# A change to a kernel

A Trainium2 kernel in raw Bass. Each change is traced through the code before it is run; then its result is given, and at the end why.

## The inputs

From the reference program:

~~~python
D_MODEL = 1024
BATCH = 1
SEQ = 512
DEPTH = 2
D_MIX = D_MODEL
HG_HEADS = 4
HG_DK = 128
HG_DV = 128
HG_W = HG_HEADS * HG_DV
HG_CHUNK = 64
NSA_HEADS = 8
NSA_KV_HEADS = 2
NSA_DH = 64
NSA_G = NSA_HEADS // NSA_KV_HEADS
NSA_W = NSA_HEADS * NSA_DH
KV_W = NSA_KV_HEADS * NSA_DH
CMP_BLOCK = 32
CMP_STRIDE = 16
CMP_HIDDEN = 128
SLC_BLOCK = 64
SLC_TOPK = 16
SLC_Q_BLOCK = 64
WINDOW = 512
Q_BLOCK = 128
FORCE_SCORE = 1e4
ROPE_THETA = 500000.0
ROPE_DIM = NSA_DH // 4
PLE_DIM = 256
RMS_EPS = 1e-6
IN_SPLITS = (HG_W,) * 5 + (NSA_W,) + (KV_W,) * 6 + (3 * NSA_HEADS, NSA_W)
IN_COLS = 5 * HG_W + NSA_W + 6 * KV_W + 3 * NSA_HEADS + NSA_W
N_MIXERS = 3
MEM_LEN = 256
DA_HEADS = 8
DA_HEAD_DIM = 64
DA_QBLOCK = 128
ROPE_THETA_2 = 10000.0
POOL_WINDOWS = (2, 4, 8, 16)
POOL_GROUPS = len(POOL_WINDOWS)
POOL_GROUP_DIM = D_MODEL // POOL_GROUPS
RET_HEADS = 4
RET_QK_DIM = D_MODEL // RET_HEADS
RET_V_DIM = 2 * RET_QK_DIM
RET_CHUNK = 128
XA_HEADS = 4
D_FF = 2816
LN_EPS = 1e-5
def setup_inputs(seed=0):
    out = dict(first_inputs(seed))
    for name, value in second_inputs(seed + 1).items():
        if name != "x":
            out[name + "_2"] = value
    return out
def setup_inputs(seed=0):
    import zlib
    import numpy as np
    out = dict(_drawn_inputs(seed))
    spreads = {}
    factors = {'norm_g': 2.875,
     'hgrn_onorm_g': 6.525,
     'nsa_qnorm_g': 8.0,
     'nsa_knorm_g': 8.0,
     'cmp_pe': 6.379,
     'ple_norm_g': 7.566,
     'da_lam_k_2': 2.735,
     'da_subln_g_2': 23.909,
     'pool_b_2': 4.067,
     'pool_scale_2': 25.389}
    for name, (base, spread) in spreads.items():
        noise = np.random.default_rng([zlib.crc32(name.encode()), seed]).standard_normal(out[name].shape)
        drawn = base * np.exp(spread * noise) if base else spread * noise
        out[name] = __import__('jax').numpy.asarray(drawn.astype(out[name].dtype))
    for name, factor in factors.items():
        out[name] = (out[name] * factor).astype(out[name].dtype)
    return out
~~~

## The kernel

This version passes the check below. Parts that the changes do not touch are left out, as marked.

~~~python
from contextlib import ExitStack
import numpy as np
import concourse.bass as bass
from concourse import mybir
P = 128
T = 512
TT = T // P
D = 1024
KC = D // P
DEPTH = 2
NF = 22
MEM = 256
MT = MEM // P
NH = 8
NC = 31
NPROJ = 28
HQ, HF, HGO, HZ, NQ, NZ, KCM, VCM, KSL, KWN = 0, 4, 8, 12, 16, 20, 24, 25, 26, 27
KZ = (HF, HZ)
VG = 280
RING = 4
# ... lines 21 to 36 left out
COL1, NPRM1 = columns([("norm_g", DEPTH * KC), ("ple_g", DEPTH * KC), ("onorm", DEPTH), ("qn", DEPTH),
# ... lines 38 to 42 left out
CC, NCONST = columns([("mean", P), ("ident", P), ("block", P), ("e64", 32), ("e128", 32), ("rot", P)])
COUNTS = {
    "sumsq": dict(sq=KC, s2=KC - 2),
    "rms": dict(stat=1, act_stat=1, var=1, v=KC, xh=KC, xl=KC),
    "ln": dict(stat=2, act_stat=2, var=1, v=KC, xh=KC, xl=KC),
    "split": dict(xh=KC, xl=KC),
    "project": dict(slab=36, prod=22, took=16),
# ... lines 50 to 65 stand in the diff
    "xa": dict(qk=16, ex=16, mx=16, pn=16, tr=16, pt=16, pv=4, oe=8),
    "xa_rest": dict(slab=12, prod=8, took=5),
    "pool": dict(slab=12, prod=8, took=5, msplit=2, pl=KC, plp=4, r=KC, sq=KC, s2=KC - 2, plt=4),
}
def plan():
# ... lines 71 to 87 left out
    for kind, layer, which in order:
        add = dict(COUNTS[kind])
# ... lines 90 to 96 left out
        before = stages[-1]["kind"] if stages else None
        stages.append(dict(kind=kind, layer=layer, which=which, before=before, pooled=before == "pool",
                           own_sq=before in ("sumsq", "pg", "pool"), **now))
# ... lines 100 to 120 left out
def program(nc, x_t, slabs, prm1, prm2, consts, rot2, rope, masks, cmp_tab, spread, causal, w1, pp_w, p_t,
            pool_w, mem_t, positions, out):
    f32, f32r, bf16, i32 = mybir.dt.float32, mybir.dt.float32r, mybir.dt.bfloat16, mybir.dt.int32
    A, F, AX = mybir.AluOpType, mybir.ActivationFunctionType, mybir.AxisListType.X
# ... lines 125 to 128 left out
    with ctx:
        def keep(name, shape, dt=f32):
            return ctx.enter_context(nc.sbuf_tensor(name, shape, dt))
# ... lines 132 to 140 left out
        causal_b = keep("causal_b", [P, P], bf16)
        sg = keep("sg", [P, 2, T])
        with nc.sbuf_tensor("w1v", [P, 16, P], f32) as w1v:
            pass
        tb = keep("tb", [P, 2, T])
# ... lines 146 to 152 stand in the diff
        lbt = keep("lbt", [P, 4, 4])
        lam = keep("lam", [P, 4])
        def views(specs):
            made = []
            with ExitStack() as scope:
                for name, shape, dt in specs:
                    made.append(scope.enter_context(nc.sbuf_tensor(name, shape, dt)))
            return made
        with nc.sbuf_tensor("x_room", [P, 2 * KC * T], f32):
            pass
        (kk_k, kk_v, blocks_k, blocks_v, _, hidk, hidv) = views([
            ("kk_k", [P, 2, T], f32), ("kk_v", [P, 2, T], f32), ("blocks_k", [P, 16, 2 * NC], f32),
# ... lines 165 to 172 stand in the diff
            ("rop", [P, 2, T], f32), ("msk", [P, 7 + 1, P], i32), ("cmt", [P, 2, TT, 32], f32),
            ("side", [P, 16, P], f32), ("spr", [16, 6 * P], f32)])
        (dq, dk, dkz, dv, drop, dspr) = views([
            ("dq", [P, KC, T], f32), ("dk", [P, KC, T], f32), ("dkz", [P, 2, KC, T], f32), ("dv", [P, TT, D], f32),
            ("drop", [P, 2, T], f32), ("dspr", [16, 8 * P], f32)])
# ... lines 178 to 189 left out
        bank = [ctx.enter_context(nc.psum_tensor(f"bank{i}", [P, T], f32)) for i in range(8)]
        mean_m = cst[:, CC["mean"]:CC["mean"] + P]
        ident = cst[:, CC["ident"]:CC["ident"] + P]
        block_m = cst[:, CC["block"]:CC["block"] + P]
        rot_m = cst[:, CC["rot"]:CC["rot"] + P]
# ... lines 195 to 197 left out
        def par(col, name, i=0, n=1):
            return prm[:, col[name] + i:col[name] + i + n]
        raw_in = [sem(f"raw_in{i}") for i in range(RING)]
        w_high, w_low = sem("w_high"), sem("w_low")
        prod = sem("prod")
        took_a, took_v = sem("took_a"), sem("took_v")
# ... lines 204 to 206 left out
        S = {k: sem("s_" + k) for k in total if k not in ("slab", "prod", "took")}
# ... lines 208 to 210 left out
        def _(sp):
# ... lines 212 to 216 left out
            for ap, src in ((rop[:], rope), (msk[:], masks), (cmt[:], cmp_tab), (spr[:], spread[:, 0:6 * P]),
                            (side[:], w1[0, 0])):
                sp.dma_start(ap, src).then_inc(params_in, 16)
            with sp.Fori(1, n_slabs // RING) as i:
                for n in range(RING):
                    sp.wait_ge(w_low, i * RING + (n - RING + 1))
# ... lines 223 to 230 left out
        def _(pool):
            def low(n, i=None):
                pool.wait_ge(w_high, n + 1 if i is None else i * RING + (n + 1))
                nc.gpsimd.tensor_tensor(wl[:, n % RING, :], raw[:, n % RING, :], wh[:, n % RING, :], A.subtract
                                        ).then_inc(w_low, 1)
            def lows(first, count):
                with pool.Fori(0, count // RING) as i:
                    for n in range(RING):
                        low(first + n, i)
                for n in range(count // RING * RING, count):
                    low(first + n)
            def norm(st):
                for c in range(KC):
# ... lines 244 to 253 stand in the diff
                        nc.gpsimd.tensor_tensor(ml[:], xm[:], mh[:], A.subtract).then_inc(S["msplit"], 1)
                    lows(st["slab"] + RING, min(after["slab"] + RING, n_slabs) - st["slab"] - RING)
        @blk.tensor
        def _(pe):
# ... lines 258 to 263 left out
            def pair(slab, kind, act_h, act_l, w, waits, extra=None):
# ... lines 265 to 271 left out
            def products(st, slab, ticket, step, pairs, split_base, act_h=xh, act_l=xl, w=T):
                pe.wait_ge(took_a, ticket)
                pe.wait_ge(took_v, ticket)
                if split_base is not None:
                    pe.wait_ge(S["xl"], split_base + 1)
                def two(i):
                    for j in range(2):
                        pe.wait_ge(w_low, i * 4 + (slab + 2 * j + 2))
                        if ticket + j > 0:
                            pe.wait_ge(took_a, i * 2 + (ticket + j - 1))
# ... lines 282 to 398 left out
            def group_stats(st, n, name, spread_m):
                for j in range(n):
                    pe.wait_ge(S["gsq"], st["gsq"] + j + 1)
                    nc.tensor.matmul(bank[0][0:16, :], group_m(name, j), sq[:, j % 2, :], start=(j == 0),
                                     stop=(j == n - 1)).then_inc(S["gst"], 1)
                pe.wait_ge(S["grs"], st["grs"] + 1)
                for j in range(n):
                    if j >= 2:
                        pe.wait_ge(S["gused"], st["gused"] + j - 1)
                    nc.tensor.matmul(bank[2 + j % 2][:], spread_m[:, j * P:(j + 1) * P], s1[0:16, :],
                                     start=True, stop=True).then_inc(S["gbc"], 1)
            def rotate(st, chunks, sem_name, base, b0):
                for j, ap in enumerate(chunks):
                    if sem_name:
                        pe.wait_ge(S[sem_name], base + j + 1)
                    if j >= 2:
                        pe.wait_ge(S["roped"], st["roped"] + j - 1)
                    nc.tensor.matmul(bank[b0 + j % 2][:], rot_m, ap, start=True, stop=True).then_inc(S["rot"], 1)
# ... lines 417 to 445 stand in the diff
                    pe.wait_ge(S["pn"], st["pn"] + g + 1)
                    if g >= 2:
                        pe.wait_ge(S["pt"], st["pt"] + g - 1)
                    for k in range(dst_tiles(t)):
                        last = nc.tensor.transpose(bank[4 + t % 2][:, k * P:(k + 1) * P], src(t, k), ident)
# ... lines 451 to 456 left out
                    nc.tensor.matmul(bank[t][:, 0:w], q[:, t * P:w], k[:, 0:w], start=True, stop=False)
                    nc.tensor.matmul(bank[t][:, t * P:w], ident_b[:], causal_b[:], start=False,
                                     stop=True).then_inc(S["qk"], 1)
            def causal_cols(buf, t, k):
# ... lines 461 to 468 stand in the diff
                def values_unit(u):
                    hd, br = u // 2, u % 2
                    o = bank[6 + (hd // 2) % 2][64 * (hd % 2):64 * (hd % 2) + 64, :]
# ... lines 472 to 477 left out
                    for k in range(TT):
                        col = 128 * br + 64 * (hd // 4)
                        last = nc.tensor.matmul(o[:, k * P:T], vgt[:, k, col:col + 64], ptt[:, u % 2, k, k * P:T],
                                                start=False, stop=(br == 1 and k == TT - 1))
                    last.then_inc(S["pv"], 1)
                score_unit(0)
# ... lines 484 to 489 stand in the diff
                values_unit(2 * NH - 1)
            def w_out(st):
                products(st, st["slab"], st["took"], st["prod"], 4, st["xl"] - KC)
            def pg(st):
                pe.wait_ge(took_a, st["took"])
                pe.wait_ge(took_v, st["took"])
                pe.wait_ge(side_in, 16 * (3 + 3 * st["layer"]))
# ... lines 497 to 505 left out
                for j in range(4):
                    pe.wait_ge(w_low, st["slab"] + 2 * j + 2)
                    if j >= 2:
                        pe.wait_ge(took_v, st["took"] + j - 1)
                        pe.wait_ge(took_a, st["took"] + j - 1)
# ... lines 511 to 518 left out
            def ffn_in(st):
# ... lines 520 to 542 left out
                        a, b = tile_of(st["slab"] + k, o)
# ... lines 544 to 546 left out
            def da_project(st):
# ... lines 548 to 550 left out
            def da_rope(st):
                pe.wait_ge(took_a, st["took"])
                pe.wait_ge(took_v, st["took"])
                pe.wait_ge(S["dp_v"], st["dp_v"])
                nc.tensor.matmul(bank[4][:, 0:2], mean_m, lam[:, 0:2], start=True, stop=True).then_inc(S["dp_p"], 1)
                rotate(st, [dq[:, j, :] for j in range(KC)] + [dk[:, j, :] for j in range(KC)], None, 0, 0)
            def da(st):
# ... lines 558 to 561 left out
                def turn(hd):
                    transposes(st, hd, lambda t, k: causal_cols(dpa[:, 1, :], t, k), lambda t: t + 1)
# ... lines 564 to 634 left out
            does = dict(rms=rms, ln=rms, project=project, compress=compress, hgrn=hgrn, nsa_prep=nsa_prep,
                        cmp_att=cmp_att, nsa=nsa, w_out=w_out, pg=pg, ffn_in=ffn_in, ffn_out=ffn_out,
                        da_project=da_project, da_rope=da_rope, da=da, xa_project=xa_project,
# ... lines 638 to 643 left out
        def _(act):
            step = Steps(act, act_steps)
            table = nc.scalar.preload_act_table
# ... lines 647 to 742 left out
                copy_tiles(st["slab"], st["prod"], 4, TT, vt[:], T)
                copy_tiles(st["slab"] + 4, st["prod"] + 4, 0, TT, vgt[:], VG)
                copy_pairs(st, st["slab"] + 8, st["took"] + 2, st["prod"] + 8, 14, proj)
            def compress(st):
                act.wait_ge(took_a, st["took"])
                act.wait_ge(took_v, st["took"])
                for g in range(2):
                    src = proj[64 * g:64 * g + 64, VCM, :]
# ... lines 751 to 774 left out
            def group_squares(st, chunks):
                for j, ap in enumerate(chunks):
                    if j >= 2:
                        act.wait_ge(S["gst"], st["gst"] + j - 1)
                    nc.scalar.activation(sq[:, j % 2, :], ap, F.Square).then_inc(S["gsq"], 1)
            def hgrn(st):
                nc.scalar.activation(lbt[:, 0, :], lbt[:, 2, :], F.Sigmoid).then_inc(S["lvl_a"], 1)
                nc.scalar.activation(lbt[:, 1, :], lbt[:, 2, :], F.Sigmoid, scale=-1.0).then_inc(S["lvl_a"], 1)
# ... lines 783 to 785 left out
                nc.scalar.activation(hk[:], proj[:, HF:HF + 4, :], F.Sigmoid, scale=-1.0).then_inc(S["lvl_a"], 1)
                nc.scalar.activation(proj[:, HF:HF + 4, :], proj[:, HF:HF + 4, :], F.Sigmoid).then_inc(S["lvl_a"], 1)
                hidden(st)
                act.dma_start(side[:], pp_w[st["layer"]]).then_inc(side_in, 16)
                for hd in range(4):
                    act.wait_ge(S["lvl_p"], st["lvl_p"] + 4 * (LEVELS - 2) + hd + 1)
                    nc.scalar.copy(ax[:, hd, 0:P], bank[hd][:, 0:P]).then_inc(S["lvl_a"], 1)
                    nc.scalar.copy(ax[:, hd, 640:768], bank[hd][:, P:2 * P]).then_inc(S["lvl_a"], 1)
                for hd in range(4):
                    act.wait_ge(S["lvl_p"], st["lvl_p"] + 4 * (LEVELS - 1) + hd + 1)
                    nc.scalar.copy(ax[:, hd, P:640], bank[hd][:]).then_inc(S["lvl_a"], 1)
                for hd in range(4):
                    act.wait_ge(S["hpv"], st["hpv"] + hd + 1)
                    if hd >= 2:
                        act.wait_ge(S["gst"], st["gst"] + hd - 1)
                    nc.scalar.activation(sq[:, hd % 2, :], bank[4 + hd][:], F.Square).then_inc(S["gsq"], 1)
                act.dma_start(pin[:, 0:2, :], p_t[st["layer"]]).then_inc(side_in, 16)
                group_rstd(st)
            def nsa_prep(st):
# ... lines 805 to 822 stand in the diff
                                     scale=scale, accum_out=small[:, 2, unit % 2, t:t + 1]).then_inc(S["ex"], 1)
            def transposed(st, unit, t, dst, k):
                act.wait_ge(S["tr"], st["tr"] + 4 * unit + t + 1)
                nc.scalar.copy(dst, bank[4 + t % 2][:, 0:k * P].rearrange("p (k t) -> p k t", k=k)
# ... lines 827 to 830 left out
            def nsa(st):
# ... lines 832 to 845 left out
            def w_out(st):
# ... lines 847 to 851 left out
            def pg(st):
# ... lines 853 to 867 left out
            def ffn_in(st):
# ... lines 869 to 900 left out
            def da_project(st):
# ... lines 902 to 904 left out
                    copy_tiles(st["slab"] + 16 + 4 * half, st["prod"] + 8 + 4 * half, 4 - 4 * half, TT,
                               dv[:, :, 512 * half:512 * half + 512], T)
            def da(st):
# ... lines 908 to 912 left out
                def turn(hd, t):
                    transposed(st, hd, t, dpt[:, hd % 2, 0:t + 1, t * P:(t + 1) * P], t + 1)
# ... lines 915 to 940 left out
                    copy_tiles(st["slab"] + 16 + 4 * half, st["prod"] + 8 + 4 * half, 4 * (1 - half), MT,
                               xv[:, :, 512 * half:512 * half + 512], T)
# ... lines 943 to 957 left out
            def pool_mix(st):
                with act.Fori(0, 2) as i:
                    for j in range(2):
# ... lines 961 to 963 left out
                        for o in range(2):
                            nc.scalar.copy(flat(xk[:, bass.ds(i * 4 + 2 * j + o, 1), :]), bank[2 * j + o][:, 0:MEM]
                                           ).then_inc(took_v if o else took_a, 1)
# ... lines 967 to 971 left out
                for t in range(MT):
                    nc.scalar.copy(xv[:, t, 0:T], bank[4 + t][:]).then_inc(took_v if t else took_a, 1)
# ... lines 974 to 977 left out
                copy_tiles(st["slab"] + 8, st["prod"] + 4, 4, MT, xv[:, :, T:2 * T], T)
            act.wait_ge(loaded, 16 * 4)
            for n in range(RING):
# ... lines 981 to 987 stand in the diff
                if st["kind"] in does:
                    if st["kind"] == "ln" and (st["layer"], st["which"]) == (1, 0):
                        act.dma_start(xm[:], mem_t).then_inc(mem_in, 16)
# ... lines 991 to 996 left out
        def _(dve):
            step = Steps(dve, dve_steps)
            V = nc.vector
            def cat(ap, n):
                return ap.rearrange("p (m o) -> p m o", o=1).broadcast_to([P, ap.shape[1], n])
# ... lines 1002 to 1009 left out
            def add_squares(st, c, sem_, value):
                dve.wait_ge(sem_, value)
                if c < KC - 2:
                    V.tensor_tensor(s2[:], s2[:], sq[:, c % 2, :], A.add).then_inc(S["s2"], 1)
# ... lines 1014 to 1022 left out
            def norm(st):
# ... lines 1024 to 1044 left out
                for c in range(KC):
                    if ln:
# ... lines 1047 to 1052 left out
                        src = sg[:, c % 2, :]
                    else:
                        g = par(COL1, "norm_g" if st["which"] == 0 else "ple_g", st["layer"] * KC + c)
                        src = h[:, c, :]
# ... lines 1057 to 1068 left out
            def copy_pairs(step0, pairs, dst, w=T):
                with dve.Fori(0, pairs // 2) as i:
                    for j in range(2):
                        dve.wait_ge(prod, i * 2 + (step0 + j + 1))
                        V.tensor_copy(flat(dst[:, bass.ds(i * 4 + 2 * j + 1, 1), :]), bank[2 * j + 1][:, 0:w]
                                      ).then_inc(took_v, 1)
            def copy_tiles(step0, banks, tiles, dst, w):
# ... lines 1076 to 1080 left out
                last.then_inc(took_v, 1)
            def project(st):
                copy_tiles(st["prod"], 4, TT, vt[:], T)
                copy_tiles(st["prod"] + 4, 0, TT, vgt[:], VG)
                copy_pairs(st["prod"] + 8, 14, proj)
            def compress(st):
# ... lines 1087 to 1092 stand in the diff
                    V.tensor_copy(kk_k[64:P, g, 0:T - 1], src[:, 1:T]).then_inc(S["cmp_v"], 1)
                for b, (kk, x) in enumerate(((kk_k, blocks_k), (kk_v, blocks_v))):
                    if b:
                        dve.wait_ge(S["cmp_a"], st["cmp_a"] + 4)
# ... lines 1097 to 1109 left out
            def compressed(st, part):
# ... lines 1111 to 1115 left out
                elif part == 1:
                    dve.wait_ge(S["cmp_p"], done["cmp_p"] + 5)
                    V.tensor_scalar(ksm[:, 1, 0:n], bank[4][:, 0:n], RMS_EPS, None, A.add).then_inc(S["cmp_v"], 1)
                else:
# ... lines 1120 to 1127 stand in the diff
                V.tensor_scalar(s2[0:16, :], bank[0][0:16, :], eps, None, A.add).then_inc(S["gvar"], 1)
                dve.wait_ge(S["gvar"], st["gvar"] + 1)
                dve.wait_ge(S["gact"], st["gact"] + 1)
                newton(sg[0:16, 0, :], s2[0:16, :], sg[0:16, 1, :], s1[0:16, :]).then_inc(S["grs"], 1)
            def hgrn(st):
                dve.wait_ge(S["lvl_a"], st["lvl_a"] + LA - 2)
                for lv in range(LEVELS):
                    if lv in (4, 6, 7):
                        compressed(st, (4, 6, 7).index(lv))
                    for hd in range(4):
# ... lines 1138 to 1164 left out
                        V.tensor_tensor(kv, kv, cat(odd, m), A.mult).then_inc(S["lvl_v"], 1)
                dve.wait_ge(S["lvl_a"], st["lvl_a"] + LA)
                group_rstd(st, 4, RMS_EPS)
                for hd in range(4):
                    dve.wait_ge(S["gbc"], st["gbc"] + hd + 1)
                    y = tb[:, hd % 2, :]
                    step(V.scalar_tensor_tensor(out=y, in0=bank[4 + hd][:], scalar=par(COL1, "onorm", st["layer"]),
# ... lines 1172 to 1181 stand in the diff
                chunks = [NQ + j for j in range(4)] + [KSL, KWN]
                for j, c in enumerate(chunks):
                    dve.wait_ge(S["gbc"], st["gbc"] + j + 1)
                    g = par(COL1, "qn", st["layer"]) if j < 4 else par(COL1, "kn", st["layer"] * 3 + j - 3)
# ... lines 1186 to 1235 stand in the diff
                    step(V.tensor_reduce(small[:, 0, u % 2, t:t + 1], bank[t][:, 0:w(t)], AX, A.max))
                    V.tensor_scalar(small[:, 1, u % 2, t:t + 1], small[:, 0, u % 2, t:t + 1], -scale, None, A.mult
                                    ).then_inc(S["mx"], 1)
            def causal_buf(buf, t):
                at = P * (t * (t + 1) // 2)
                return buf[:, at:at + (t + 1) * P]
            def nsa(st):
# ... lines 1243 to 1278 left out
            def w_out(st):
# ... lines 1280 to 1289 left out
            def pg(st):
# ... lines 1291 to 1301 left out
            def ffn_in(st):
# ... lines 1303 to 1309 left out
            def da_prep(st):
# ... lines 1311 to 1321 left out
                src = ang
                for p in parts:
                    step(V.scalar_tensor_tensor(out=r, in0=k, scalar=-float(p), in1=src, op0=A.mult, op1=A.add))
                    src = r
# ... lines 1326 to 1332 left out
            def da_project(st):
                copy_pairs(st["prod"], 4, dq)
                copy_pairs(st["prod"] + 4, 4, dk)
                for half in range(2):
                    copy_tiles(st["prod"] + 8 + 4 * half, 4 - 4 * half, TT, dv[:, :, 512 * half:512 * half + 512], T)
# ... lines 1338 to 1357 stand in the diff
                    V.tensor_copy(dq[:, hd, :], bank[6 + hd % 2][:]).then_inc(S["oe"], 1)
                for hd in range(NH):
                    maxima(st, 2 * hd, 0.125, lambda t: (t + 1) * P)
                    if hd == 0:
# ... lines 1362 to 1373 left out
                    for t in range(TT):
                        p0, p1 = causal_buf(dpa[:, 0, :], t), causal_buf(dpa[:, 1, :], t)
                        V.scalar_tensor_tensor(out=p1, in0=p1, scalar=small[:, 3, 1, t:t + 1], in1=p0, op0=A.mult,
                                               op1=A.add).then_inc(S["pn"], 1)
# ... lines 1378 to 1380 left out
            def da_norm(st):
                dve.wait_ge(S["oe"], st["oe"])
                group_rstd(st, NH, LN_EPS)
                for j in range(NH):
                    dve.wait_ge(S["gbc"], st["gbc"] + j + 1)
# ... lines 1386 to 1396 left out
                    copy_tiles(st["prod"] + 8 + 4 * half, 4 * (1 - half), MT, xv[:, :, 512 * half:512 * half + 512], T)
            def xa_rest(st):
                copy_pairs(st["prod"], 4, xq)
                copy_tiles(st["prod"] + 4, 4, MT, xv[:, :, T:2 * T], T)
# ... lines 1401 to 1417 left out
            def pool_mix(st):
                clear_sums(True)
                for c in range(KC):
                    g = c // 2
                    src, x = h[:, c, :], h[:, c, :]
                    for k in range(g + 1):
# ... lines 1424 to 1427 left out
                        src = dst
# ... lines 1429 to 1431 left out
                    V.tensor_tensor(pooled[:, c, 0:16], sg[:, 0, 0:16], x[:, 0:16], A.subtract).then_inc(S["pl"], 1)
                dve.wait_ge(S["pl"], st["pl"] + KC)
                for g in range(4):
# ... lines 1435 to 1444 left out
                    for o in range(2):
                        c = 2 * g + o
                        V.scalar_tensor_tensor(out=h[:, c, :], in0=h[:, c, :], scalar=ALPHA, in1=tb[:, o, :],
                                               op0=A.mult, op1=A.add).then_inc(S["r"], 1)
# ... lines 1449 to 1451 left out
                    for o in range(2):
                        add_squares(st, 2 * g + o, S["sq"], st["sq"] + 2 * g + o + 1)
            dve.wait_ge(loaded, 16 * 4)
            V.tensor_copy(causal_b[:], tb[:, 0, 0:P]).then_inc(consts_made, 1)
            V.tensor_copy(ident_b[:], ident).then_inc(consts_made, 1)
# ... lines 1457 to 1463 stand in the diff
                if st["kind"] in does:
                    does[st["kind"]](st)
def shape_constants():
    eye = np.eye(P, dtype=np.float32)
# ... lines 1468 to 1484 left out
    rope = np.zeros((P, 2, T), np.float32)
# ... lines 1486 to 1494 left out
    seen = (np.arange(32)[None, None, :] * 16 + 31 <= tok)
# ... lines 1496 to 1503 left out
    return dict(consts=consts, rope=rope, masks=masks, cmp_tab=cmp_tab, spread=spread.reshape(16, 8 * P),
                causal=causal, rot2=rotation(32, 64), inv=inv2[np.arange(P) % 32][:, None],
                cnt=np.tile(cnt.reshape(1, 64), (P, 1)))
# ... lines 1507 to 1546 left out
        def memory(half=None):
# ... lines 1548 to 1613 left out
~~~

## The check

Each version is built for the chip and then run in the instruction-level simulator with its race detector on. The run must end, and the outputs must be finite and agree with the reference within bounds. A version can fail by a data race, a semaphore race, a deadlock, NaN or inf, wrong values, a read of memory that it has not written, or a refusal by the build. The simulator fills memory that was never written with NaN and refuses most reads of bytes that still belong to an earlier tile.

## Change 1, to the kernel above

~~~diff
--- before.py
+++ after.py
@@ -50,16 +50,17 @@
     "compress": dict(cmp_p=5, cmp_a=9, cmp_v=8),
     "hgrn": dict(lvl_v=4 * LEVELS, lvl_p=4 * LEVELS, lvl_a=LA + 12, gst=4, gsq=4, gvar=1, gact=1, grs=1,
                  gbc=4, gused=4, hpv=4),
-    "nsa_prep": dict(gst=6, gsq=6, gvar=1, gact=1, grs=1, gbc=6, gused=6, rot=6, roped=6),
-    "cmp_att": dict(ca_p=4, ca_v=8, ca_a=9, ca_t=4),
+    "nsa_prep": dict(gst=6, gsq=6, gvar=1, gact=1, grs=1, gbc=6, gused=6, rot=6, roped=6, xcos=6,
+                     zeroed=4, ca_p=1, ca_v=2, ca_a=2),
+    "cmp_att": dict(ca_a=2, ca_t=1),
     "nsa": dict(qk=64, ex=64, mx=64, pn=64, tr=64, pt=64, pv=16, oe=4),
     "w_out": dict(slab=8, prod=4, took=4, r=KC // 2, sq=KC // 2, s2=KC - 2),
     "pg": dict(slab=8, prod=4, took=4, r=KC, sq=KC, s2=KC - 2),
     "ffn_in": dict(slab=2 * NF, prod=NF, took=NF, hh=NF, hv=NF, hl=NF),
     "ffn_out": dict(slab=NF, prod=NF - TAIL + 4, took=4, r=KC // 2, sq=KC // 2, s2=KC - 2),
-    "da_project": dict(slab=24, prod=16, took=10),
+    "da_project": dict(slab=24, prod=16, took=10, zeroed=2),
     "da_prep": dict(dp_v=3, dp_a=3, dp_p=1),
-    "da_rope": dict(rot=16, roped=16),
+    "da_rope": dict(rot=16, roped=16, xcos=16),
     "da": dict(qk=64, ex=64, mx=64, pn=32, tr=32, pt=32, pv=8, oe=8),
     "da_norm": dict(gst=8, gsq=8, gvar=1, gact=1, grs=1, gbc=8, gused=8),
     "xa_project": dict(slab=24, prod=16, took=10, msplit=2),
@@ -146,7 +147,7 @@
         sq = keep("sq", [P, 2, T])
         s1 = keep("s1", [P, T])
         s2 = keep("s2", [P, T])
-        kc = keep("kc", [P, 2, NC])
+        kc = keep("kc", [P, 2, 32])
         vc = keep("vc", [P, 2, 64])
         small = keep("small", [P, 4, 2, 4])
         ksm = keep("ksm", [P, 3, 64])
@@ -165,8 +166,8 @@
             ("blocks_v", [P, 16, 2 * NC], f32), ("gap", [P, 12 * T + 1024 - 4 * T - 64 * NC], f32), ("hidk", [P, 64], f32),
                                                ("hidv", [P, 2, 4, 32], f32)])
         (hk, ad, ax) = views([("hk", [P, 4, T], f32), ("ad", [P, 4, T], f32), ("ax", [P, 4, 768], f32)])
-        (pa, ptt, pct, cp) = views([("pa", [P, 2, 1280], f32), ("ptt", [P, 2, TT, T], f32),
-                                    ("pct", [P, 2, T], f32), ("cp", [P, NH, 32], f32)])
+        (pa, ptt, pct) = views([("pa", [P, 2, 1280], f32), ("ptt", [P, 2, TT, T], f32),
+                                    ("pct", [P, 2, T], f32)])
         xh, xl = keep("xh", [P, KC, T], f32r), keep("xl", [P, KC, T], f32r)
         (proj, vt, vgt, rop, msk, cmt, side, spr) = views([
             ("proj", [P, NPROJ, T], f32), ("vt", [P, TT, T], f32), ("vgt", [P, TT, VG], f32),
@@ -244,10 +245,41 @@
                     pool.wait_ge(S["xh"], st["xh"] + c + 1)
                     nc.gpsimd.tensor_tensor(xl[:, c, :], h[:, c, :] if st["kind"] == "ln" else tb[:, c % 2, :],
                                             xh[:, c, :], A.subtract).then_inc(S["xl"], 1)
+            def cosines(st, n, ready, x, table):
+                for j in range(n):
+                    if ready:
+                        pool.wait_ge(S[ready], st[ready] + j + 1)
+                    if j >= 2:
+                        pool.wait_ge(S["roped"], st["roped"] + j - 1)
+                    nc.gpsimd.tensor_tensor(sq[:, j % 2, :], x(j), table[:, 0, :], A.mult).then_inc(S["xcos"], 1)
+            def nsa_prep(st):
+                pool.wait_ge(S["gused"], st["gused"])
+                pool.wait_ge(w_low, st["slab"] + RING)
+                for n in range(4):
+                    half, z = n // 2, KZ[n % 2]
+                    nc.gpsimd.memset(proj[64 - 64 * half:P - 64 * half, z + half:z + 4:2, :], 0.0
+                                     ).then_inc(S["zeroed"], 1)
+                    pool.wait_ge(S["zeroed"], st["zeroed"] + n + 1)
+                cosines(st, 6, "gused", lambda j: proj[:, (NQ, NQ + 1, NQ + 2, NQ + 3, KSL, KWN)[j], :], rop)
+            def da_rope(st):
+                pool.wait_ge(took_a, st["took"])
+                pool.wait_ge(took_v, st["took"])
+                cosines(st, 2 * KC, None, lambda j: (dq if j < KC else dk)[:, j % KC, :], drop)
             lows(0, RING)
             for st, after in zip(stages, stages[1:] + [total]):
                 if st["kind"] in ("rms", "ln") and after["xh"] > st["xh"]:
                     norm(st)
+                elif st["kind"] == "nsa_prep":
+                    nsa_prep(st)
+                elif st["kind"] == "da_rope":
+                    da_rope(st)
+                elif st["kind"] == "da_project":
+                    lows(st["slab"] + RING, after["slab"] - st["slab"] - RING)
+                    pool.wait_ge(w_low, after["slab"])
+                    for half in range(2):
+                        nc.gpsimd.memset(dkz[64 - 64 * half:P - 64 * half, half, :, :], 0.0).then_inc(S["zeroed"], 1)
+                        pool.wait_ge(S["zeroed"], st["zeroed"] + half + 1)
+                    lows(after["slab"], RING)
                 elif after["slab"] > st["slab"]:
                     if st["kind"] == "pool":
                         pool.wait_ge(S["msplit"], st["msplit"] + 1)
@@ -417,29 +449,33 @@
             def nsa_prep(st):
                 pe.wait_ge(S["gused"], st["gused"])
                 group_stats(st, 6, "e64", spr)
-                rotate(st, [proj[:, NQ + j, :] for j in range(4)] + [proj[:, KSL, :], proj[:, KWN, :]],
-                       "gused", st["gused"], 6)
-            def cmp_att(st):
-                pe.wait_ge(S["roped"], st["roped"])
+                chunks = [proj[:, NQ + j, :] for j in range(4)] + [proj[:, KSL, :], proj[:, KWN, :]]
+                def turn(j):
+                    pe.wait_ge(S["gused"], st["gused"] + j + 1)
+                    if j >= 2:
+                        pe.wait_ge(S["roped"], st["roped"] + j - 1)
+                    nc.tensor.matmul(bank[6 + j % 2][:], rot_m, chunks[j], start=True, stop=True).then_inc(S["rot"], 1)
+                for j in range(2):
+                    turn(j)
+                pe.wait_ge(S["gused"], st["gused"] + 4)
                 pe.wait_ge(S["cmp_v"], st["cmp_v"])
                 for t in range(TT):
-                    if t >= 2:
-                        pe.wait_ge(S["ca_v"], st["ca_v"] + 2 * (t - 2) + 1)
                     for hd in range(NH):
                         r = slice(64 * (hd % 2), 64 * (hd % 2) + 64)
-                        b = bank[4 * (hd % 2) + t % 2]
-                        last = nc.tensor.matmul(b[:, 32 * (hd // 2):32 * (hd // 2) + NC],
+                        c = t * P + 32 * (hd // 2)
+                        last = nc.tensor.matmul(bank[4 + hd % 2][:, c:c + 32],
                                                 proj[r, NQ + hd // 2, t * P:(t + 1) * P], kc[r, hd // 4, :],
                                                 start=True, stop=True)
-                    last.then_inc(S["ca_p"], 1)
-                for t in range(TT):
-                    pe.wait_ge(S["ca_v"], st["ca_v"] + 2 * t + 2)
-                    if t >= 2:
-                        pe.wait_ge(S["ca_a"], st["ca_a"] + 2 * t - 1)
-                    for g in range(2):
-                        last = nc.tensor.transpose(bank[2 + t % 2][:, g * P:(g + 1) * P],
-                                                   cp[:, 4 * g:4 * g + 4, :].rearrange("p a c -> p (a c)"), ident)
-                    last.then_inc(S["ca_t"], 1)
+                last.then_inc(S["ca_p"], 1)
+                for j in range(2, 6):
+                    turn(j)
+            def cmp_att(st):
+                pe.wait_ge(S["ca_v"], st["ca_v"])
+                for g in range(2):
+                    for t in range(TT):
+                        last = nc.tensor.transpose(bank[4 + g][:, t * P:(t + 1) * P],
+                                                   sg[:, t // 2, (t % 2) * 256 + g * P:(t % 2) * 256 + (g + 1) * P], ident)
+                last.then_inc(S["ca_t"], 1)
             def transposes(st, unit, src, dst_tiles, tokens=TT):
                 for t in range(TT):
                     g = 4 * unit + t
@@ -461,8 +497,7 @@
                 at = P * (t * (t + 1) // 2)
                 return buf[:, at + k * P:at + (k + 1) * P]
             def nsa(st):
-                pe.wait_ge(S["ca_a"], st["ca_a"])
-                pe.wait_ge(S["ca_v"], st["ca_v"])
+                pe.wait_ge(S["roped"], st["roped"])
                 def score_unit(u):
                     hd, br = u // 2, u % 2
                     scores(st, u, proj[:, HQ + hd // 2, :], proj[:, KZ[br] + 2 * (hd // 4) + hd % 2, :])
@@ -484,6 +519,8 @@
                 for u in range(2 * NH):
                     if u + 1 < 2 * NH:
                         score_unit(u + 1)
+                    if u == 0:
+                        pe.wait_ge(S["ca_a"], st["ca_a"])
                     transposes(st, u, lambda t, k: causal_cols(pa[:, u % 2, :], t, k), lambda t: t + 1)
                     if u:
                         values_unit(u - 1)
@@ -805,18 +842,14 @@
                 act.wait_ge(S["gused"], st["gused"])
                 group_squares(st, [proj[:, NQ + j, :] for j in range(4)] + [proj[:, KSL, :], proj[:, KWN, :]])
                 group_rstd(st)
-            def cmp_att(st):
                 nc.scalar.activation(vgt[:, :, 256:280], vgt[:, :, 256:280], F.Sigmoid).then_inc(S["ca_a"], 1)
                 table(F.Exp)
-                for t in range(TT):
-                    act.wait_ge(S["ca_v"], st["ca_v"] + 2 * t + 1)
-                    nc.scalar.activation(sg[:, 0, 0:256].rearrange("p (h c) -> p h c", h=NH)[:, :, 0:NC],
-                                         sg[:, 0, 0:256].rearrange("p (h c) -> p h c", h=NH)[:, :, 0:NC],
-                                         F.Exp, scale=0.125).then_inc(S["ca_a"], 1)
-                    act.wait_ge(S["ca_t"], st["ca_t"] + t + 1)
-                    nc.scalar.copy(pct[:, :, t * P:(t + 1) * P],
-                                   bank[2 + t % 2][:, 0:256].rearrange("p (g t) -> p g t", g=2)
-                                   ).then_inc(S["ca_a"], 1)
+                act.wait_ge(S["ca_v"], st["ca_v"] + 1)
+                nc.scalar.activation(sg[:], sg[:], F.Exp, scale=0.125).then_inc(S["ca_a"], 1)
+            def cmp_att(st):
+                act.wait_ge(S["ca_t"], st["ca_t"] + 1)
+                for g in range(2):
+                    nc.scalar.copy(pct[:, g, :], bank[4 + g][:]).then_inc(S["ca_a"], 1)
             def exp(st, unit, t, scale, buf, w):
                 act.wait_ge(S["mx"], st["mx"] + 4 * unit + t + 1)
                 nc.scalar.activation(buf, bank[t][:, 0:w], F.Exp, bias=small[:, 1, unit % 2, t:t + 1],
@@ -981,7 +1014,7 @@
                 high(n)
             act.wait_ge(consts_made, 3)
             does = dict(sumsq=sumsq, rms=norm, ln=norm, split=split, project=project, compress=compress, hgrn=hgrn,
-                        nsa_prep=nsa_prep, cmp_att=cmp_att, nsa=nsa, w_out=w_out, pg=pg, ffn_in=ffn_in,
+                        nsa_prep=nsa_prep, nsa=nsa, w_out=w_out, pg=pg, ffn_in=ffn_in,
                         ffn_out=ffn_out, da_prep=da_prep, da_project=da_project, da=da, da_norm=da_norm,
                         xa_project=xa_project, xa=xa, pool=pool_mix, xa_rest=xa_rest)
             for st in stages:
@@ -1087,6 +1120,7 @@
                 dve.wait_ge(took_a, st["took"])
                 dve.wait_ge(took_v, st["took"])
                 step(V.memset(hidv[:], 0.0))
+                step(V.memset(kc[:], 0.0))
                 for g in range(2):
                     src = proj[64 * g:64 * g + 64, KCM, :]
                     V.tensor_copy(kk_k[0:64, g, :], src).then_inc(S["cmp_v"], 1)
@@ -1120,8 +1154,9 @@
                     dve.wait_ge(S["cmp_v"], done["cmp_v"] + 7)
                     dve.wait_ge(S["cmp_a"], done["cmp_a"] + 9)
                     step(newton(ksm[:, 2, 0:n], ksm[:, 1, 0:n], ksm[:, 0, 0:n], ksm[:, 0, 0:n]))
-                    V.scalar_tensor_tensor(out=kc[:].rearrange("p g c -> p (g c)"), in0=bank[6][:, 0:n],
-                                           scalar=par(COL1, "kn", st["layer"] * 3), in1=ksm[:, 0, 0:n], op0=A.mult,
+                    V.scalar_tensor_tensor(out=kc[:, :, 0:NC], in0=bank[6][:, 0:n].rearrange("p (g c) -> p g c", g=2),
+                                           scalar=par(COL1, "kn", st["layer"] * 3),
+                                           in1=ksm[:, 0, 0:n].rearrange("p (g c) -> p g c", g=2), op0=A.mult,
                                            op1=A.mult).then_inc(S["cmp_v"], 1)
             def group_rstd(st, n, eps):
                 dve.wait_ge(S["gst"], st["gst"] + n)
@@ -1172,10 +1207,6 @@
                                                 in1=proj[:, HGO + hd, :], op0=A.mult, op1=A.mult))
                     step(V.tensor_tensor(y, y, bank[2 + hd % 2][:], A.mult))
                     V.tensor_tensor(proj[:, HGO + hd, :], y, proj[:, HZ + hd, :], A.mult).then_inc(S["gused"], 1)
-            def rope(st, j, x, table, outs):
-                step(V.tensor_tensor(tb[:, 0, :], x, table[:, 0, :], A.mult))
-                dve.wait_ge(S["rot"], st["rot"] + j + 1)
-                return outs
             def nsa_prep(st):
                 dve.wait_ge(S["gused"], st["gused"])
                 group_rstd(st, 6, RMS_EPS)
@@ -1186,50 +1217,49 @@
                     V.scalar_tensor_tensor(out=proj[:, c, :], in0=proj[:, c, :], scalar=g, in1=bank[2 + j % 2][:],
                                            op0=A.mult, op1=A.mult).then_inc(S["gused"], 1)
                 dve.wait_ge(S["gused"], st["gused"] + 6)
-                for z in KZ:
-                    for half in range(2):
-                        step(V.memset(proj[64 - 64 * half:P - 64 * half, z + half:z + 4:2, :], 0.0))
-                for j, c in enumerate(chunks):
-                    step(V.tensor_tensor(tb[:, 0, :], proj[:, c, :], rop[:, 0, :], A.mult))
+                s = sg[:].rearrange("p a (t h c) -> p (a t) h c", t=2, h=NH)
+                flat_s = sg[:].rearrange("p a (t c) -> p (a t) c", c=32)
+                mx, den = ksm[:, 0, 0:TT * NH], ksm[:, 1, 0:TT * NH]
+                def seen(i, n=NH):
+                    return cmt[:, i, :, :].rearrange("p t (o c) -> p t o c", o=1).broadcast_to([P, TT, n, 32])
+                def turn(j):
                     dve.wait_ge(S["rot"], st["rot"] + j + 1)
-                    step(V.tensor_tensor(tb[:, 1, :], bank[6 + j % 2][:], rop[:, 1, :], A.mult))
+                    m, x = tb[:, j % 2, :], sq[:, j % 2, :]
+                    step(V.tensor_tensor(m, bank[6 + j % 2][:], rop[:, 1, :], A.mult))
+                    dve.wait_ge(S["xcos"], st["xcos"] + j + 1)
                     if j < 4:
-                        V.tensor_tensor(proj[:, HQ + j, :], tb[:, 0, :], tb[:, 1, :], A.add).then_inc(S["roped"], 1)
-                        dve.wait_ge(S["roped"], st["roped"] + j + 1)
-                        continue
+                        V.tensor_tensor(proj[:, HQ + j, :], x, m, A.add).then_inc(S["roped"], 1)
+                        return
+                    dve.wait_ge(S["zeroed"], st["zeroed"] + 4)
                     for g in range(2):
                         src = slice(64 * g, 64 * g + 64)
                         for half in range(2):
                             last = V.tensor_tensor(proj[64 * half:64 * half + 64, KZ[j - 4] + 2 * g + half, :],
-                                                   tb[src, 0, :], tb[src, 1, :], A.add)
+                                                   x[src, :], m[src, :], A.add)
                             if g + half < 2:
                                 step(last)
                     last.then_inc(S["roped"], 1)
-                    dve.wait_ge(S["roped"], st["roped"] + j + 1)
-            def cmp_att(st):
-                s = sg[:, 0, 0:256].rearrange("p (h c) -> p h c", h=NH)[:, :, 0:NC]
-                mx, den = ksm[:, 0, 0:NH], ksm[:, 0, 8:8 + NH]
-                def heads(ap):
-                    return ap.rearrange("p (o c) -> p o c", o=1).broadcast_to([P, NH, NC])
-                step(V.memset(cp[:], 0.0))
-                for t in range(TT):
-                    dve.wait_ge(S["ca_p"], st["ca_p"] + t + 1)
-                    for o in range(2):
-                        step(V.tensor_tensor(s[:, o:NH:2, :],
-                                             bank[4 * o + t % 2][:, 0:P].rearrange("p (h c) -> p h c", h=4)[:, :, 0:NC],
-                                             heads(cmt[:, 1, t, 0:NC])[:, 0:4, :], A.add))
-                    step(V.tensor_reduce(mx, s, AX, A.max))
-                    V.tensor_tensor(s, s, cat(mx, NC), A.subtract).then_inc(S["ca_v"], 1)
-                    dve.wait_ge(S["ca_a"], st["ca_a"] + 2 * t + 2)
-                    step(V.tensor_tensor(s, s, heads(cmt[:, 0, t, 0:NC]), A.mult))
-                    step(V.tensor_reduce(den, s, AX, A.add))
-                    step(V.tensor_scalar(den, den, 1e-30, None, A.max))
-                    step(V.reciprocal(den, den))
-                    step(V.tensor_tensor(den, den, vgt[:, t, 256:264], A.mult))
-                    if t:
-                        dve.wait_ge(S["ca_t"], st["ca_t"] + t)
-                    V.tensor_tensor(cp[:, :, 0:NC], s, cat(den, NC), A.mult).then_inc(S["ca_v"], 1)
-                    dve.wait_ge(S["ca_v"], st["ca_v"] + 2 * t + 2)
+                turn(0)
+                turn(1)
+                dve.wait_ge(S["ca_p"], st["ca_p"] + 1)
+                for o in range(2):
+                    step(V.tensor_tensor(s[:, :, o:NH:2, :], bank[4 + o][:].rearrange("p (t h c) -> p t h c", t=TT, h=4),
+                                         seen(1, 4), A.add))
+                step(V.tensor_reduce(mx, flat_s, AX, A.max))
+                V.tensor_tensor(flat_s, flat_s, cat(mx, 32), A.subtract).then_inc(S["ca_v"], 1)
+                turn(2)
+                turn(3)
+                dve.wait_ge(S["ca_a"], st["ca_a"] + 2)
+                step(V.tensor_tensor(s, s, seen(0), A.mult))
+                step(V.tensor_reduce(den, flat_s, AX, A.add))
+                step(V.tensor_scalar(den, den, 1e-30, None, A.max))
+                step(V.reciprocal(den, den))
+                step(V.tensor_tensor(den.rearrange("p (t h) -> p t h", t=TT), den.rearrange("p (t h) -> p t h", t=TT),
+                                     vgt[:, :, 256:264], A.mult))
+                V.tensor_tensor(flat_s, flat_s, cat(den, 32), A.mult).then_inc(S["ca_v"], 1)
+                turn(4)
+                turn(5)
+                dve.wait_ge(S["roped"], st["roped"] + 6)
             def maxima(st, u, scale, w):
                 for t in range(TT):
                     dve.wait_ge(S["qk"], st["qk"] + 4 * u + t + 1)
@@ -1338,20 +1368,19 @@
             def da_rope(st):
                 dve.wait_ge(took_a, st["took"])
                 dve.wait_ge(took_v, st["took"])
-                step(V.memset(dkz[64:P, 0, :, :], 0.0))
-                step(V.memset(dkz[0:64, 1, :, :], 0.0))
+                dve.wait_ge(S["zeroed"], st["zeroed"])
                 for j in range(2 * KC):
-                    x = (dq if j < KC else dk)[:, j % KC, :]
-                    step(V.tensor_tensor(tb[:, 0, :], x, drop[:, 0, :], A.mult))
                     dve.wait_ge(S["rot"], st["rot"] + j + 1)
-                    step(V.tensor_tensor(tb[:, 1, :], bank[j % 2][:], drop[:, 1, :], A.mult))
+                    m, x = tb[:, j % 2, :], sq[:, j % 2, :]
+                    step(V.tensor_tensor(m, bank[j % 2][:], drop[:, 1, :], A.mult))
+                    dve.wait_ge(S["xcos"], st["xcos"] + j + 1)
                     if j < KC:
-                        V.tensor_tensor(x, tb[:, 0, :], tb[:, 1, :], A.add).then_inc(S["roped"], 1)
+                        V.tensor_tensor(dq[:, j, :], x, m, A.add).then_inc(S["roped"], 1)
                     else:
-                        step(V.tensor_tensor(dkz[0:64, 0, j - KC, :], tb[0:64, 0, :], tb[0:64, 1, :], A.add))
-                        V.tensor_tensor(dkz[64:P, 1, j - KC, :], tb[64:P, 0, :], tb[64:P, 1, :], A.add
+                        step(V.tensor_tensor(dkz[0:64, 0, j - KC, :], x[0:64, :], m[0:64, :], A.add))
+                        V.tensor_tensor(dkz[64:P, 1, j - KC, :], x[64:P, :], m[64:P, :], A.add
                                         ).then_inc(S["roped"], 1)
-                    dve.wait_ge(S["roped"], st["roped"] + j + 1)
+                dve.wait_ge(S["roped"], st["roped"] + 2 * KC)
             def da(st):
                 def out_head(hd):
                     dve.wait_ge(S["pv"], st["pv"] + hd + 1)
@@ -1457,7 +1486,7 @@
             V.tensor_tensor(lbt[:, 2, :], par(COL1, "lb", 4, 4), par(COL1, "lb", 0, 4), A.subtract
                             ).then_inc(consts_made, 1)
             does = dict(sumsq=sumsq, rms=norm, ln=norm, split=split, project=project, compress=compress, hgrn=hgrn,
-                        nsa_prep=nsa_prep, cmp_att=cmp_att, nsa=nsa, w_out=w_out, pg=pg, ffn_in=ffn_in,
+                        nsa_prep=nsa_prep, nsa=nsa, w_out=w_out, pg=pg, ffn_in=ffn_in,
                         ffn_out=ffn_out, da_prep=da_prep, da_project=da_project, da_rope=da_rope, da=da,
                         da_norm=da_norm, xa_project=xa_project, xa=xa, pool=pool_mix, xa_rest=xa_rest)
             for st in stages:
~~~

### Trace

1. The hunks in order.
   - COUNTS: `nsa_prep` gains `xcos=6, zeroed=4, ca_p=1, ca_v=2, ca_a=2`; `cmp_att` becomes `ca_a=2, ca_t=1`; `da_project` gains `zeroed=2`; `da_rope` gains `xcos=16`.
   - `kc` grows from [P, 2, 31] to [P, 2, 32].
   - The view `cp` goes; `pct` keeps its place.
   - GpSimd: new `cosines`, `nsa_prep`, `da_rope` and a `da_project` branch, touching `sq`, `proj`, `dkz`.
   - TensorE: `nsa_prep` interleaves rotations (banks 6, 7) with compressed scores (banks 4, 5); `cmp_att` does eight transposes into banks 4, 5.
   - TensorE `nsa`: the leading waits become `roped`; a `ca_a` wait is placed at `u == 0`.
   - ScalarE: the sigmoid and one Exp over `sg` move into `nsa_prep`; `cmp_att` keeps two copies into `pct`.
   - ScalarE `does` (after `act.wait_ge(consts_made, 3)`): `cmp_att=cmp_att` is dropped.
   - VectorE `compress`: memset of `kc`; `compressed` writes `kc[:, :, 0:NC]`.
   - VectorE `nsa_prep` and `da_rope` rewritten; `cmp_att` deleted there and from its `does`.

2. Space and `kc`. `kc` grows by 8 bytes a partition, so no sum is needed. Column 31 of `kc` is new; does anything write it? `step(V.memset(kc[:], 0.0))` in `compress` does, before the `cmp_v` increments that TensorE waits for with `pe.wait_ge(S["cmp_v"], st["cmp_v"])`. Closed.

3. Score layout. For t = 0, hd = 0 the output is `bank[4][:, 0:32]`; for t = 2, hd = 5 it is `bank[5]` columns 320 to 352; for t = 3, hd = 7 it is columns 480 to 512 of bank 5. Even heads use row group 0-63 and odd heads 64-127, each with its own bank. The Trainium skill's PSUM page warns that different row tiles in one bank collide; here they are in different banks. Every matmul has `start=True`, which clears bits and not data, and nothing accumulates across them, so the columns survive.

4. Views on VectorE. `sg` is [P, 2, 512], and 512 = 2 * 8 * 32, so `s` is [P, 4, 8, 32]. `s[:, :, o:NH:2, :]` is [P, 4, 4, 32], equal to the bank view and to `seen(1, 4)`. `flat_s` is [P, 32, 32] and `mx`, `den` are 32 wide inside 64 columns of `ksm`. Three free dims fit a three-dimensional pattern. `den` viewed as [P, 4, 8] matches `vgt[:, :, 256:264]`. Column 31 has 31*16+31 = 527 > 511, so `seen` is false there.

5. Is `sq` overwritten by GpSimd while TensorE still reads squares? `cosines` j = 0 waits `gused` + 1; VectorE raises that after `group_rstd`, which waits `gst` + 6, so all six reads are over. At j = 2 GpSimd waits `roped` + 1, and at j = 5 `roped` + 4, so the slot's previous reader is done. `tb[:, j % 2]` reuse at j = 2 follows `rot` + 3, which follows `roped` + 1. Closed.

6. Memsets of `proj`. They wait for `gused` at the stage start, after the last gated output of `hgrn`. Half 0 clears partitions 64-127 of slots z and z+2; half 1 clears 0-63 of z+1 and z+3. VectorE writes the opposite halves after `zeroed` + 4. Disjoint and ordered.

7. `da_project` on GpSimd: 24 slabs, 20 lows, a wait on its own `w_low`, two memsets, then four lows. The total matches the former count. VectorE waits `zeroed` at the stage base in `da_rope`. GpSimd's first two reads of `drop` there wait only `took_a` and `took_v`; the stage order and the writers of `drop` in `da_prep` stand in lines left out, so that point stays open. It comes far later than the first layer.

8. Rotation order in `nsa_prep`. TensorE issues turns 0 and 1, the scores, then turns 2 to 5. Turn 2 waits `roped` + 1. VectorE does turns 0, 1, waits `ca_p` + 1, then turns 2, 3, waits `ca_a` + 2, then turns 4, 5. ScalarE gives the first `ca_a` for the sigmoid and the second for the Exp after `ca_v` + 1. In layer 0 the values are `ca_p` 1, `ca_v` 2, `ca_a` 2. No cycle inside this stage.

9. `cmp_att` on TensorE waits `st["ca_v"]` = 2, reached. It writes banks 4 and 5 and raises `ca_t` to 1. Who copies those banks to `pct`? The ScalarE function: `nc.scalar.copy(pct[:, g, :], bank[4 + g][:]).then_inc(S["ca_a"], 1)`, twice. Does ScalarE call it? Its loop runs `if st["kind"] in does:`, and its `does` now reads `nsa_prep=nsa_prep, nsa=nsa, w_out=w_out`. The hunk's context has `high(n)` and `act.wait_ge(consts_made, 3)`, so this is ScalarE's table and not VectorE's, whose table is changed in the last hunk. ScalarE therefore skips the kind.

10. Could another line raise `ca_a`? Printed increments are the sigmoid, the Exp and the two uncalled copies. ScalarE's `nsa` body is left out, but it is untouched by the change and belonged to a version in which `cmp_att` was dispatched as its own stage, with `ca_a` counted under that stage. Nothing printed supplies the missing two.

11. TensorE in `nsa`, layer 0: `score_unit(0)`, then `score_unit(1)`, then `pe.wait_ge(S["ca_a"], st["ca_a"])`. The base there is 2 from `nsa_prep` plus 2 from `cmp_att`, that is 4. The semaphore stands at 2. ScalarE moves on to `nsa`, where `transposed` needs `tr`, which TensorE raises only after this wait. ScalarE's next `ca_a` increments would be in layer 1's `nsa_prep`, behind `nsa`, whose turned tiles it cannot get. VectorE likewise stalls on values that TensorE never makes. All stop.

12. Does something fail before that point? Banks 0 to 3 written by scores had their readers done by `roped`, as VectorE's group broadcasts precede its turns. Banks 6 and 7 are guarded by `roped`. Since TensorE stops before the transposes, unwritten `pct` is never read. No earlier race shows in the printed lines.

13. Weighing: the missing dispatch is certain on every schedule and is met in layer 0. The open `drop` question is later and only possible. The forecast is a hang: TensorE waits for `ca_a` at 4 while it stays at 2.

Verdict before the run: it deadlocks (chance of passing: 4 in 100).

### Result

The version deadlocked.

~~~text
DeadlockException: Deadlock detected!
simulate(): machine quiescent with 28 timeline(s) still parked — deadlock:
  core 0 I-11811: parked on SemWait { wait: SyncWait { sync_type: semaphore, id: 129, ant_name: Some("s_ex"), wait_mode: sem_ge_imm, wait_value: Some(8), wait_reg: None }, receive_overhead_ns: 7 }
  core 0 I-15622: parked on SemWait { wait: SyncWait { sync_type: semaphore, id: 105, ant_name: Some("w_low"), wait_mode: sem_ge_reg, wait_value: None, wait_reg: Some("SP_tmp_72") }, receive_overhead_ns: 0 }
  core 0 I-1682: parked on SemWait { wait: SyncWait { sync_type: semaphore, id: 119, ant_name: Some("s_ca_a"), wait_mode: sem_ge_imm, wait_value: Some(4), wait_reg: None }, receive_overhead_ns: 12 }
[cut]
~~~

## Trying a fix

Steps 9 to 11 found this fault. I-1682, parked on `s_ca_a` with `wait_value: Some(4)`, matches TensorE's wait at `u == 0`; the `s_ex` wait for 8 likely follows from it. ScalarE's dispatch table needs `cmp_att` back. The message is cut.

~~~diff
--- before.py
+++ after.py
@@ -1015,5 +1015,5 @@
             act.wait_ge(consts_made, 3)
             does = dict(sumsq=sumsq, rms=norm, ln=norm, split=split, project=project, compress=compress, hgrn=hgrn,
-                        nsa_prep=nsa_prep, nsa=nsa, w_out=w_out, pg=pg, ffn_in=ffn_in,
+                        nsa_prep=nsa_prep, cmp_att=cmp_att, nsa=nsa, w_out=w_out, pg=pg, ffn_in=ffn_in,
                         ffn_out=ffn_out, da_prep=da_prep, da_project=da_project, da=da, da_norm=da_norm,
                         xa_project=xa_project, xa=xa, pool=pool_mix, xa_rest=xa_rest)
~~~

The restored entry makes ScalarE run both copies into `pct`, so `ca_a` reaches 4 and its count of 2 for `cmp_att` is met in each layer. VectorE's table rightly lacks the kind, since its function is gone. The patch adds no storage. The main risk is a fault that the hang hid, above all GpSimd's read of `drop` in `da_rope`, whose order after `da_prep` rests on lines left out. A pass is more likely than not. Chance of passing: 72 in 100.

The patched version passed the check.

The pass confirms that the one restored entry ends the hang, and that nothing it hid fails the check. It cures the fault and gives up no overlap and no part of the change; VectorE's table needs no such entry. The forecast's worry over `drop` guessed at left-out lines. The simulator reported no race there, and the patched version was not run on a chip.

## Why change 1 failed

The rule that decides the case is the code's own count: a stage's base is the sum of the per-stage counts of the stages before it, so an increment that those counts include must be made by a function that its engine really runs, before a wait that counts on it can pass. Before the change ScalarE's `does` held `cmp_att`, and its function supplied the stage's whole `ca_a` count. Lowering the count would only have silenced the wait, with `pct` left unfilled. A chip would hang as well (not run): the Trainium skill's hang page lists an unsatisfiable semaphore wait as a cause.

The trace in hindsight. Step 9 decided it, by seeing that ScalarE's table loses the stage; step 11 gave the count. One clause of step 11 is loose: "stalls on values that TensorE never makes". The message shows a wait on `s_ex`, which ScalarE raises, so that wait is likely VectorE held by ScalarE.

Step 10 rested on ScalarE's left-out `nsa` body; the failing wait and the pass of the patched version with two more increments bear it out. Step 7's question about `drop` was not settled by the hang. The patched version has the same `da_rope` lines and no race was reported there; for the chip that settles nothing.

To carry over. When part of a stage's work is moved into another stage and its entry is deleted from a dispatch table, check for each engine's table whether its function still makes an increment that the per-stage counts include and that a wait on any engine needs.
